# A change to a kernel

A Trainium2 kernel in raw Bass. Each change is traced through the code before it is run; then its result is given, and at the end why.

## The inputs

From the reference program:

~~~python
D_MODEL = 1024
BATCH = 1
SEQ = 256
DEPTH = 1
GRID_W = 64
CTX_LEN = 256
N_MIXERS = 2
CONV_WIDTH = 3
GLA_HEADS = 4
GLA_DK_TOT = D_MODEL // 2
GLA_DV_TOT = D_MODEL
GLA_DK = GLA_DK_TOT // GLA_HEADS
GLA_DV = GLA_DV_TOT // GLA_HEADS
GLA_GATE_RANK = 16
GLA_TAU = 16.0
GLA_CHUNK = 64
D_FF = -(-8 * D_MODEL // (3 * 256)) * 256
N_ADA = 6
EPS = 1e-6
DEPTH_2 = 2
D_FF_2 = 2816
N_NORMS = 6
HEAD_DIM = 64
CONV_CH = 512
CONV_K = 31
SWA_HQ = 8
SWA_HKV = 2
SWA_G = SWA_HQ // SWA_HKV
WINDOW = 128
BLK = 128
FOX_H = 16
AB_IN = 2 * CONV_CH + SWA_HQ * HEAD_DIM + 2 * SWA_HKV * HEAD_DIM
AB_OUT = CONV_CH + SWA_HQ * HEAD_DIM
FOX_IN = 3 * FOX_H * HEAD_DIM + FOX_H
FOX_OUT = FOX_H * HEAD_DIM
NEG = -1e30
_drawn_inputs = setup_inputs
def setup_inputs(seed=0):
    out = dict(first_inputs(seed))
    for name, value in second_inputs(seed + 1).items():
        if name != "x":
            out[name + "_2"] = value
    return out
def setup_inputs(seed=0):
    import zlib
    import numpy as np
    out = dict(_drawn_inputs(seed))
    spreads = {}
    factors = {'norm1_g': 3.016, 'norm2_g': 6.493, 'conv_ln_b_2': 2.976}
    for name, (base, spread) in spreads.items():
        noise = np.random.default_rng([zlib.crc32(name.encode()), seed]).standard_normal(out[name].shape)
        drawn = base * np.exp(spread * noise) if base else spread * noise
        out[name] = __import__('jax').numpy.asarray(drawn.astype(out[name].dtype))
    for name, factor in factors.items():
        out[name] = (out[name] * factor).astype(out[name].dtype)
    return out
~~~

## The kernel

This version passes the check below. Parts that the changes do not touch are left out, as marked.

~~~python
from contextlib import ExitStack
import concourse.bass as bass
from concourse import mybir
ALU = mybir.AluOpType
ACT = mybir.ActivationFunctionType
F32 = mybir.dt.float32
F32R = mybir.dt.float32r
AX_X = mybir.AxisListType.X
P = 128
SEQ = 256
TOKT = SEQ // P
D = 1024
KT = D // P
EPS = 1e-6
# ... lines 15 to 32 left out
CONV, FFN0, FFN1, AB, FFN2, FFN3, FOX, FFN4 = range(8)
UNITS = {CONV: 16, AB: 11, FOX: 16}
# ... lines 35 to 40 left out
C_CONVW, C_CB, C_LNG, C_LNB, C_PRE = 0, 24, 28, 32, 36
# ... lines 42 to 46 left out
HALF = D // 2
QUARTER = D // 4
# ... lines 49 to 53 left out
NORMED = (CONV, FFN0, AB, FOX)
FOLDED = (FFN1, FFN2, FFN3, FFN4)
# ... lines 56 to 63 left out
STAT_Y = 18
# ... lines 65 to 75 left out
def block_program(nc, out, **w):
# ... lines 77 to 85 left out
    def ffn_weights(s):
# ... lines 87 to 90 left out
        layer, half = {FFN1: (0, 0), FFN2: (0, 1), FFN3: (1, 0), FFN4: (1, 1)}[s]
# ... lines 92 to 94 left out
    def norm_row(layer, i):
        return w["norm_g_2"][layer, i:i + 1, :].to_broadcast([P, D])
    PRE_ROW = {FFN1: (0, 0), AB: (0, 2), FFN2: (0, 4), FFN3: (1, 0), FOX: (1, 2), FFN4: (1, 4)}
    POST_ROW = {FFN1: (0, 1), AB: (0, 3), FFN2: (0, 5), FFN3: (1, 1), FOX: (1, 3), FFN4: (1, 5)}
    with ExitStack() as ctx:
        def sb(name, shape, dt=F32):
            return ctx.enter_context(nc.sbuf_tensor(name, shape, dt))
        def sem(name):
            return ctx.enter_context(nc.semaphore(name))
        ps = ctx.enter_context(nc.psum_tensor("ps", [P, 8, 512], F32))
        raw = sb("raw", [P, NSLOT, SLOT])
        w_hi = sb("w_hi", [P, NSLOT, SLOT], F32R)
        w_lo = sb("w_lo", [P, NSLOT, SLOT], F32R)
        x = sb("x_sb", [P, TOKT, D])
        tmp = sb("tmp", [P, TOKT, D])
        xn = sb("xn", [P, TOKT, D])
        xT_hi = sb("xT_hi", [P, KT, SEQ], F32R)
        xT_lo = sb("xT_lo", [P, KT, SEQ], F32R)
        yT_hi = sb("yT_hi", [P, KT, SEQ], F32R)
        yT_lo = sb("yT_lo", [P, KT, SEQ], F32R)
        act_pair = sb("act_pair", [P, 2 * TOKT, FCH])
        sil = act_pair[:, 0:TOKT, :]
        hid = act_pair[:, TOKT:2 * TOKT, :]
        hT_hi = sb("hT_hi", [P, 2, SEQ], F32R)
        hT_lo = sb("hT_lo", [P, 2, SEQ], F32R)
        rows = sb("rows", [P, 4, D])
        ident = sb("ident", [P, P])
        ones = sb("ones", [P, P])
        upper = sb("upper", [P, P])
        par_rows = sb("par_rows", [P, 2, P])
        par = sb("par", [P, N_PAR])
        cw31 = sb("cw31", [P, P])
        mask32 = sb("mask32", [P, 32])
        cond = sb("cond", [P, KT])
        eps = sb("eps", [P, 1])
        warm = sb("warm", [P, 28])
        mod = sb("mod", [P, 2, KT])
        stat = sb("stat", [P, 3, 32])
        sinks = sb("sinks", [P, SWA_HQ])
        soft = sb("soft", [P, 8, 64])
        zf = sb("zf", [P, 8, 2 * FOX_H])
        zf_raw = sb("zf_raw", [P, KT, FOX_H])
        cT = sb("cT", [P, SEQ])
        arena = sb("arena", [P, 11776])
        def part(at, *shape):
            n = 1
            for k in shape:
                n *= k
            assert at + n <= 11776
            ap = arena[:, at:at + n]
            if len(shape) == 1:
                return ap
            names = "abcd"[:len(shape)]
            return ap.rearrange(f"p ({' '.join(names)}) -> p {' '.join(names)}",
                                **dict(zip(names[1:], shape[1:])))
        rows_flat = rows[:, :, :].rearrange("p r d -> p (r d)")
        quarter_raw = [[part(4096 * q + 2048 * a, 4, 2, QUARTER) for a in range(2)] for q in range(2)]
        quarter_raw.append([rows_flat[:, 2048 * a:2048 * a + 2048].rearrange("p (k s c) -> p k s c", k=4, s=2) for a in range(2)])
        quarter_raw.append([b[:, :, :].rearrange("p t (u s c) -> p (t u) s c", u=2, s=2) for b in (tmp, xn)])
        ada_v_raw = part(0, 2, 2, D)
        ada_p_raw = [part(4096, 2, D), xn[:, :, :]]
        ada_acc = part(6144, D)
        mod_raw = [ada_v_raw[:, 0, :, :], ada_v_raw[:, 1, :, :], rows[:, 2:4, :], tmp[:, :, :]]
        half_sum = act_pair[:, 0:TOKT, :].rearrange("p t c -> p (t c)")
        scale2_sum = act_pair[:, TOKT:2 * TOKT, :].rearrange("p t c -> p (t c)")
        cond_rows = part(11296, P)[0:KT, :]
        cond32 = part(11424, KT, 32)
        sel = part(11680, 3)
        gate_c = part(7168, CCT, SEQ)
        u_pad = part(8192, CCT, SEQ // GRID_W, GRID_W + 2)
        conv_acc = part(9248, CCT, SEQ)
        conv_y = part(10272, CCT, SEQ)
        xnT = part(9248, KT, SEQ)
        alibi = part(0, SWA_HQ, 384)
        rep = part(3072, 4, CCT, REP_W)
        sig = part(7616, TOKT, CONV_CH)
        acc31 = part(7616, CCT, SEQ)
        p_ab = part(8640, 2, 2, 384)
        pT_ab = part(10176, 2, 2, 384)
        ln_y = part(8640, TOKT, CONV_CH)
        ab_y = part(10176, CCT, SEQ)
        ab_rows = rows[:, 2:4, :].rearrange("p a d -> p (a d)")
# ... lines 177 to 181 left out
        tap_w = [b[:, :, :].rearrange("p t d -> p (t d)").rearrange("p (m g c) -> p m g c", m=TAPM // 2, g=CG)
                 for b in (xn, tmp)]
        q_fox = part(0, KT, SEQ)
        k_fox = part(2048, KT, SEQ)
        decay = part(4096, FOX_H, 384)
        zf_hi, zf_lo = [v[:, 4:8, :].rearrange("p k c -> p (k c)").rearrange("p (k c) -> p k c", k=KT) for v in (yT_hi, yT_lo)]
        zf_4 = part(7168, 4, SEQ)
        pT_fox = part(10240, 2, 2, 384)
        v_fox = tmp
        p_fox = xn[:, :, :].rearrange("p t d -> p (t d)")[:, 0:1536].rearrange(
            "p (b h s) -> p b h s", b=2, h=2)
        q_of = {AB: q_ab, FOX: q_fox}
        p_of = {AB: p_ab, FOX: p_fox}
        pT_of = {AB: pT_ab, FOX: pT_fox}
# ... lines 196 to 199 left out
        w_used = sem("w_used")
# ... lines 201 to 205 left out
        part_lo = sem("part_lo")
        xnT_first = sem("xnT_first")
        rest_landed = sem("rest_landed")
        half_ps = sem("half_ps")
        half_sb = sem("half_sb")
        mod_landed = [sem(f"mod_landed{i}") for i in range(4)]
        mod_sum_ps = sem("mod_sum_ps")
        mod_sum_sb = sem("mod_sum_sb")
        sum_cleared = sem("sum_cleared")
        sum_bias = sem("sum_bias")
        cond32_ok = sem("cond32_ok")
        mod_mid = sem("mod_mid")
        xnT_raw = sem("xnT_raw")
        mod_ps = sem("mod_ps")
        mod_ok = sem("mod_ok")
        xnT_ok = sem("xnT_ok")
        misc_landed = sem("misc_landed")
        consts = sem("consts")
        c_landed = sem("c_landed")
        c_ps = sem("c_ps")
        par_ps = sem("par_ps")
        par_ready = sem("par_ready")
        cond_ready = sem("cond_ready")
        ada_p_landed = [sem(f"ada_p_landed{i}") for i in range(2)]
        ada_p_bias = sem("ada_p_bias")
        ada_p_done = sem("ada_p_done")
        ada_ps = sem("ada_ps")
        ada_row_a = sem("ada_row_a")
        ada_row_v = sem("ada_row_v")
        tap_cleared = sem("tap_cleared")
        g2_row_landed = sem("g2_row_landed")
        y_tok0 = sem("y_tok0")
        y_sq = sem("y_sq")
        y_std = sem("y_std")
        y_rstd = sem("y_rstd")
        x_sq = sem("x_sq")
        x_std = sem("x_std")
        x_rstd = sem("x_rstd")
        x_mid = sem("x_mid")
        gained = sem("gained")
        gain_sq = sem("gain_sq")
        both_sq = sem("both_sq")
        gain_ok = sem("gain_ok")
        t_done = sem("t_done")
        x_new = sem("x_new")
        xn_done = sem("xn_done")
        xT_ps = sem("xT_ps")
        xT_hi_ok = sem("xT_hi_ok")
        xT_ok = sem("xT_ok")
        rows_landed = sem("rows_landed")
        out_landed = sem("out_landed")
        up_tok0 = sem("up_tok0")
        sil_done = sem("sil_done")
        hid_done = sem("hid_done")
        hT_ps = sem("hT_ps")
        hT_hi_ok = sem("hT_hi_ok")
        hT_ok = sem("hT_ok")
        evac_a = sem("evac_a")
        evac_v = sem("evac_v")
        pads = sem("pads")
        tap = sem("tap")
        tap_first = sem("tap_first")
        ada_p_part = sem("ada_p_part")
        a_tok0 = sem("a_tok0")
        glu_ps = sem("glu_ps")
        tap_w_ok = sem("tap_w_ok")
        rep_landed = sem("rep_landed")
        conv_pe = sem("conv_pe")
# ... lines 274 to 311 left out
        def weight_count(n):
            return n + 1
# ... lines 314 to 317 left out
        def y_unit(b):
            return BASE[b] + UNITS.get(b, FFN_UNITS) - 1
        first_item = {AB: 0, FOX: 4}
        out_kt = {AB: 4, FOX: 0}
# ... lines 322 to 329 left out
        def ffn_index(s):
            return (FFN0, FFN1, FFN2, FFN3, FFN4).index(s)
        block = ctx.enter_context(nc.Block())
        @block.sync
        def _(sp):
# ... lines 335 to 350 left out
            def load_rows(s):
# ... lines 352 to 354 left out
                post = w["final_g"].rearrange("(a d) -> a d", a=1).to_broadcast([P, D]) if s == FFN0 \
                    else norm_row(*POST_ROW[s])
                sp.dma_start(rows[:, 1, :], post).then_inc(rows_landed, 16)
                if s + 1 in NORMED:
                    sp.dma_start(rows[:, 0, :], norm_row(*PRE_ROW[s + 1])).then_inc(rows_landed, 16)
# ... lines 360 to 370 left out
            ada_1 = ada_w[:, :, 0:2 * D].rearrange("p k (s c) -> p k s c", s=2)
# ... lines 372 to 377 left out
            def load_mod(q):
# ... lines 379 to 383 left out
                sp.dma_start(mod_raw[q % 4], ada_w[:, k:k + 2, section * D:(section + 1) * D]).then_inc(mod_landed[q % 4], 16)
# ... lines 385 to 387 left out
            def load_conv(i):
                section, k0, half = conv_units[i]
                load(n + i, 0, columns(n + i, conv_in, k0, section * D + half * 512, 512))
            def load_conv_out(i):
                load(n + 12 + i, 0, pair_rows(n + 12 + i, conv_out, 2 * i))
            def load_part(i, a):
                section, k0, half = conv_units[i]
                dst, src = columns(n + i, conv_in, k0, section * D + half * 512, 512)[a]
# ... lines 396 to 422 left out
            sp.dma_start(rows[:, 0, :], w["norm2_g"].to_broadcast([P, D])).then_inc(g2_row_landed, 16)
# ... lines 424 to 435 left out
            sp.dma_start(zf_raw[:, :, :], fox_in[:, :, 3 * D:3 * D + FOX_H]).then_inc(misc_landed, 16)
            load_ffn(FFN0)
            load_ffn(FFN1)
# ... lines 439 to 463 left out
            n = BASE[FOX]
            for c0 in (2 * D, 2 * D + 512):
# ... lines 466 to 468 left out
            for c0 in range(0, D, 256):
                for section in (0, 1):
                    load(n, 0, columns(n, fox_in, 0, section * D + c0, 256, kts=8))
                    n += 1
            load_rows(FOX)
# ... lines 474 to 484 left out
        def _(pe):
# ... lines 486 to 494 left out
            def turn_x(s, t):
                if s in NORMED:
                    pe.wait_ge(xn_done, xn_count(s, t))
                for h in range(2):
                    if s == FFN1:
# ... lines 500 to 504 left out
                    for k in range(4):
                        tr = pe.transpose(ps[:, turn_bank(s, t, h), tok(k)], (xn if s in NORMED else x)[:, t, tok(4 * h + k)], ident[:, :])
# ... lines 507 to 525 left out
            def first_units(s, banks):
# ... lines 527 to 537 left out
                fresh_lo(s, n, 0, 1, banks[1]).then_inc(w_used, 1)
            def second_unit(s, bank):
                fresh_hi(s, BASE[s] + 1, 1, 1, bank)
                fresh_lo(s, BASE[s] + 1, 1, 1, bank).then_inc(w_used, 1)
# ... lines 542 to 553 left out
            def down_part(n, aT_hi, aT_lo, k0, t, first, last, j=0, ks=(0, 1)):
                hi, lo = unit(n, j)
                for k in ks:
                    for h in range(2):
                        c = slice(k * D + h * 512, k * D + (h + 1) * 512)
# ... lines 559 to 561 left out
            def ffn(s):
# ... lines 563 to 567 left out
                def chunk(n_a, j_hid, j, first):
# ... lines 569 to 571 left out
                    up_part(n_a, 0, 1, j).then_inc(w_used, 1)
                    turn_hid(s, j_hid)
                    up_part(n_a + 1, 4, 0, j).then_inc(up_tok0, 1)
                    up_part(n_a + 1, 4, 1, j).then_inc(w_used, 1)
                    pe.wait_ge(hT_ok, NCH * f + j_hid + 1)
                    down_part(n_a + 2, hT_hi, hT_lo, 0, 0, first, False, j)
                    down_part(n_a + 2, hT_hi, hT_lo, 0, 1, first, False, j).then_inc(w_used, 1)
# ... lines 579 to 588 left out
                up_part(last - 3, 0, 1).then_inc(w_used, 1)
                turn_hid(s, NCH - 2)
                up_part(last - 2, 4, 0).then_inc(up_tok0, 1)
                up_part(last - 2, 4, 1).then_inc(w_used, 1)
# ... lines 593 to 601 left out
                down_part(last, yT_hi, yT_lo, 0, 0, False, True).then_inc(y_tok0, 1)
                down_part(last - 1, hT_hi, hT_lo, 0, 1, False, False).then_inc(w_used, 1)
# ... lines 604 to 606 left out
                down_part(last, yT_hi, yT_lo, 0, 1, False, True, ks=(1,)).then_inc(w_used, 1)
                if s + 1 in NORMED:
                    keep_warm(WARM_NORMED)
            def channel_ks(i, bank, u, hi, lo, k):
# ... lines 611 to 615 left out
                if k == 3:
                    mm.then_inc(w_used, 1)
# ... lines 618 to 621 left out
            def channel_part(i, k):
# ... lines 623 to 625 left out
                if k == 3:
                    pe.wait_ge(raw_done, weight_count(i))
# ... lines 628 to 667 left out
            def pair_part(n, h, bank):
# ... lines 669 to 674 left out
                if h == 1:
                    mm.then_inc(w_used, 1)
# ... lines 677 to 717 left out
            for t in range(TOKT):
                pe.wait_ge(xn_done, t + 1)
                for k in range(KT):
                    tr = pe.transpose(ps[:, k // 2, (k % 2) * SEQ + t * P:(k % 2) * SEQ + (t + 1) * P], xn[:, t, tok(k)], ident[:, :])
# ... lines 722 to 774 left out
            for i, tk in ((0, 0), (0, 1), (1, 0), (1, 1), (2, 0), (3, 0), (2, 1), (3, 1)):
                pe.wait_ge(yT_ok, i // 2 + 1)
                mm = down_part(n + 12 + i, yT_hi, yT_lo, 2 * i, tk, i == 0, i == 3)
                if tk:
                    mm.then_inc(w_used, 1)
                elif i == 3:
                    mm.then_inc(y_tok0, 1)
# ... lines 782 to 789 left out
            ffn(FFN1)
# ... lines 791 to 795 left out
            token_part(n + 2, 0, 7, 1).then_inc(w_used, 1)
# ... lines 797 to 802 left out
            token_part(n + 3, 1, 7, 1).then_inc(w_used, 1)
# ... lines 804 to 811 left out
            mm.then_inc(w_used, 1)
# ... lines 813 to 868 left out
            down_part(n + 7, yT_hi, yT_lo, 4, 1, True, False).then_inc(w_used, 1)
            down_part(n + 8, yT_hi, yT_lo, 6, 1, False, False).then_inc(w_used, 1)
            pe.wait_ge(yT_ok, 3)
            down_part(n + 9, yT_hi, yT_lo, 0, 0, False, False)
            down_part(n + 10, yT_hi, yT_lo, 2, 0, False, True).then_inc(y_tok0, 1)
            down_part(n + 9, yT_hi, yT_lo, 0, 1, False, False).then_inc(w_used, 1)
            down_part(n + 10, yT_hi, yT_lo, 2, 1, False, True, ks=(0,))
            turn_x(FFN2, 0)
            down_part(n + 10, yT_hi, yT_lo, 2, 1, False, True, ks=(1,)).then_inc(w_used, 1)
            ffn(FFN2)
            ffn(FFN3)
            n = BASE[FOX]
            def value_part(u, t):
                mm = token_part(n + u, u % 2, 4 + 2 * (u // 2) + t, t)
                if t == 1:
                    mm.then_inc(w_used, 1)
# ... lines 885 to 899 left out
            first_units(FOX, (4, 5))
            pe.wait_ge(xT_ok, 4 * FOX + 4)
# ... lines 902 to 923 left out
            def out_part(u, t, ks=(0, 1)):
# ... lines 925 to 928 left out
                if t == 1:
                    mm.then_inc(w_used, 1)
                elif u == 15:
                    mm.then_inc(y_tok0, 1)
# ... lines 933 to 938 left out
            for i in range(FOX_H // 2):
                if i:
                    turn_probs(FOX, i - 1)
                pe.wait_ge(evac_a, EVAC_AB + 2 + 2 * (i // 2 + 1))
                scores(FOX, i)
                half(2 * i + 1)
                if i:
                    head_outputs(FOX, i - 1)
                half(2 * i + 2)
            turn_probs(FOX, 7)
            out_part(14, 1, ks=(0,))
            head_outputs(FOX, 7)
# ... lines 951 to 958 left out
        def _(act):
            warmed = [0]
            def warm_up(func):
                c = warmed[0]
                warmed[0] += 1
                act.activation(warm[:, c:c + 1], eps[:, 0:1], func)
            def split(n, j=0, wait_used=True):
                v = weight_count(n) - 1
                if n >= TOTAL:
                    return
                act.wait_ge(landed[slot_of(n)], landed_count(n) + 32 * j if isinstance(j, int) else j * 32 + landed_count(n))
                if not (isinstance(j, int) and v + NSLOT * j < NSLOT):
                    act.wait_ge(w_used, v - NSLOT + 1 + NSLOT * j)
                g = gain_column(n)
                if g is None:
                    act.activation(w_hi[:, slot_of(n), :], raw[:, slot_of(n), :], ACT.Copy).then_inc(hi_ready, 1)
                else:
                    for k in range(4):
                        c = slice(k * 512, (k + 1) * 512)
                        a = act.activation(w_hi[:, slot_of(n), c], raw[:, slot_of(n), c], ACT.Copy, scale=par[:, g + k:g + k + 1])
                    a.then_inc(hi_ready, 1)
            def quarter(n, k):
                if k == 0:
                    act.wait_ge(landed[slot_of(n)], landed_count(n))
                    act.wait_ge(w_used, weight_count(n) - NSLOT)
                g = gain_column(n)
                c = slice(k * 512, (k + 1) * 512)
                act.activation(w_hi[:, slot_of(n), c], raw[:, slot_of(n), c], ACT.Copy,
                               scale=1.0 if g is None else par[:, g + k:g + k + 1]).then_inc(hi_ready if k == 3 else hi_piece, 1)
            def square_root(c, src, junk, sq, std, count, less=0):
                act.activation(junk, src, ACT.Square, scale=D ** -0.5, accum_out=stat[:, 0, c:c + 1]).then_inc(sq, 1)
                act.wait_ge(sq, count - less)
                act.activation(stat[:, 1, c:c + 1], stat[:, 0, c:c + 1], ACT.Sqrt, bias=eps[:, 0:1]).then_inc(std, 1)
            def root_y(b, t):
                act.wait_ge(w_used if t else y_tok0, weight_count(y_unit(b)) if t else b + 1)
                e = 2 * (b - FFN1) + t
                square_root(STAT_Y + e, ps[:, 4 + 2 * t:6 + 2 * t, :].rearrange("p b n -> p (b n)"), xn[:, t, :],
                            y_sq, y_std, e + 1)
            def root_x(e, t):
                square_root(2 * e + t, x[:, t, :], (tmp if e else xn)[:, t, :], x_sq, x_std, 2 * e + t + 1, 2 if e > FINAL_EVENT else 0)
            def turned_hi(s, t):
                for h in range(2):
                    act.wait_ge(xT_ps, 4 * s + 2 * t + h + 1)
                    if s == FFN0:
                        for k in range(4):
                            a = act.activation(xT_hi[:, 4 * h + k, t * P:(t + 1) * P], ps[:, turn_bank(s, t, h), k * P:(k + 1) * P],
                                               ACT.Identity, bias=mod[:, 0, 4 * h + k:4 * h + k + 1])
                    else:
                        a = act.activation(xT_hi[:, 4 * h:4 * h + 4, t * P:(t + 1) * P],
                                           ps[:, turn_bank(s, t, h), :].rearrange("p (k c) -> p k c", k=4), ACT.Copy)
                    a.then_inc(xT_hi_ok, 1)
            def between(b, func=None):
                s = b + 1
                def before(t):
                    act.wait_ge(x_new, x_count(b, t, 1))
                    root_x(x_event(s), t)
                def after(t):
                    if b > FFN0:
                        root_y(b, t)
                def summed_square(t):
                    c = 2 * FINAL_EVENT + t
                    act.wait_ge(x_mid, 2 * t + 2)
                    act.activation(tmp[:, t, :], x[:, t, :], ACT.Square, scale=D ** -0.5,
                                   accum_out=stat[:, 0, c:c + 1]).then_inc(x_sq, 1)
                def gained_square(t):
                    c = 2 * x_event(s) + t
                    act.wait_ge(gained, t + 1)
                    act.wait_ge(x_sq, 2 * FINAL_EVENT + t + 1)
                    act.activation(tmp[:, t, :], xn[:, t, :], ACT.Square, scale=D ** -0.5,
                                   accum_out=stat[:, 0, c:c + 1]).then_inc(gain_sq, 1)
                n = BASE[s] + 1 if s < 8 else None
                if b == CONV:
# ... lines 1031 to 1049 left out
                elif s in FOLDED:
# ... lines 1051 to 1063 left out
                    else:
# ... lines 1065 to 1072 left out
                        act.activation(stat[:, 1, f:f + 2], stat[:, 0, f:f + 2], ACT.Sqrt, bias=eps[:, 0:1]).then_inc(x_std, 2)
                        act.wait_ge(both_sq, 1)
                        act.activation(stat[:, 1, c:c + 2], stat[:, 2, c:c + 2], ACT.Sqrt).then_inc(x_std, 2)
# ... lines 1076 to 1080 left out
            def ffn(s):
                f, n = ffn_index(s), BASE[s]
                v = weight_count(n)
                def gates(j):
                    for t in range(TOKT):
                        if t == 0:
                            act.wait_ge(up_tok0, NCH * f + 1 + j)
                        else:
                            act.wait_ge(w_used, v + 1 if isinstance(j, int) and j == 0 else v + 3 * j)
                        c = 2 * x_event(s) + t
                        act.activation(sil[:, t, :], ps[:, t, 0:FCH], ACT.Silu,
                                       scale=stat[:, 2, c:c + 1] if s in FOLDED else 1.0).then_inc(sil_done, 1)
# ... lines 1093 to 1109 left out
                def gate_row(h):
                    act.wait_ge(ada_ps, 4 + h)
                    act.activation(rows[:, 2, h * 512:(h + 1) * 512], ps[:, 3, :], ACT.Copy).then_inc(ada_row_a, 1)
# ... lines 1113 to 1118 left out
                warm_up(ACT.Sqrt)
# ... lines 1120 to 1123 left out
            act.dma_start(par_rows[C_B1:C_B1 + 16, 0, :], w["ada_b"][:, 0:2 * D].rearrange("l (r q) -> (l r) q", q=P)).then_inc(par_landed, 16)
# ... lines 1125 to 1128 left out
            warm_up(ACT.Sqrt)
# ... lines 1130 to 1144 left out
            def split_part(i, a):
                act.wait_ge((landed if a else part_landed)[slot_of(i)], 16 * (i // NSLOT + 1))
                if i >= NSLOT and a == 0:
                    act.wait_ge(w_used, weight_count(i) - NSLOT)
                c = slice(1024 * a, 1024 * a + 1024)
                act.activation(w_hi[:, slot_of(i), c], raw[:, slot_of(i), c], ACT.Copy).then_inc(hi_ready if a else part_hi, 1)
            def modulated_hi(b):
                act.wait_ge(mod_ok, b + 1)
                for k in (2 * b, 2 * b + 1):
                    a = act.activation(xT_hi[:, k, :], xnT[:, k, :], ACT.Identity, scale=mod[:, 1, k:k + 1], bias=mod[:, 0, k:k + 1])
# ... lines 1155 to 1177 left out
            def gate_out(h):
                act.wait_ge(w_used, weight_count(n + (7 if h else 3)))
# ... lines 1180 to 1183 left out
            def middle_taps(h):
                act.wait_ge(evac_v, 3 if h else 1)
                for c in range(CCT):
                    wt = C_CONVW + KT + 4 * h + c
                    act.activation(conv_acc[:, c, :].rearrange("p (r c) -> p r c", r=4), u_pad[:, c, :, 1:1 + GRID_W], ACT.Copy,
                                   scale=par[:, wt:wt + 1]).then_inc(tap_first, 1)
# ... lines 1190 to 1210 left out
            act.activation(rows[:, 1, :], ps[:, 0:2, :].rearrange("p b n -> p (b n)"), ACT.Copy).then_inc(ada_row_a, 1)
            act.wait_ge(ada_ps, 3)
            act.activation(mod[:, 0, :], ps[:, 2, 0:KT], ACT.Copy).then_inc(ada_row_a, 1)
            def exps(s, i):
# ... lines 1215 to 1217 left out
                for b in range(2):
                    for g in range(2):
                        a = c + 2 * b + g
                        d = p_of[s][:, i % 2, g, 0:P] if b == 0 else p_of[s][:, i % 2, g, P:3 * P]
                        e = act.activation(d, d, ACT.Exp, bias=soft[:, 1, a:a + 1], accum_out=soft[:, 3, a:a + 1])
# ... lines 1223 to 1234 left out
            ffn(FFN1)
            between(FFN1, ACT.Sigmoid)
# ... lines 1237 to 1241 left out
            def conv_out(c):
                act.wait_ge(conv_pe, 2 * (c // 2) + 2)
                act.activation(acc31[:, c, :], ps[:, 6 + c // 2, (c % 2) * SEQ:(c % 2 + 1) * SEQ], ACT.Identity,
                               bias=par[:, C_CB + c:C_CB + c + 1]).then_inc(conv_done, 1)
            def queries_out(u):
                act.wait_ge(w_used, weight_count(n + u))
# ... lines 1248 to 1251 left out
            act.wait_ge(w_used, weight_count(n + 1))
# ... lines 1253 to 1260 left out
            act.wait_ge(w_used, weight_count(n + 4))
# ... lines 1262 to 1288 left out
            warm_up(ACT.Sqrt)
            for t in range(TOKT):
                act.wait_ge(ln_stat, t + 1)
                act.activation(zf[:, 7, 8 * t + 2:8 * t + 3], zf[:, 7, 8 * t + 1:8 * t + 2], ACT.Sqrt, bias=eps[:, 0:1]).then_inc(ln_std, 1)
# ... lines 1293 to 1297 left out
            for c in range(CCT):
                a = act.activation(ab_y[:, c, :], ps[:, 6 + c // 2, (c % 2) * SEQ:(c % 2 + 1) * SEQ], ACT.Silu,
                                   scale=par[:, C_LNG + c:C_LNG + c + 1], bias=par[:, C_LNB + c:C_LNB + c + 1])
# ... lines 1301 to 1303 left out
            warm_up(ACT.Sqrt)
# ... lines 1305 to 1311 left out
            n = BASE[FOX]
            act.wait_ge(zf_p, 1)
            act.activation(zf_4[:, 0, :], ps[:, 0, 0:SEQ], ACT.Identity, bias=par[:, C_BF:C_BF + 1]).then_inc(zf_a, 1)
# ... lines 1315 to 1317 left out
            act.activation(zf_4[:, 2, :], zf_4[:, 2, :], ACT.Ln, bias=1.0).then_inc(zf_e, 1)
            def distances(i):
                act.wait_ge(d_ps, i + 1)
                for g in range(2):
                    h = 2 * i + g
                    src = ps[:, g, 0:SEQ]
                    act.activation(decay[:, h, 0:P], src[:, 0:P], ACT.Identity, bias=zf[:, 6, h:h + 1])
                    a = act.activation(decay[:, h, P:3 * P], src, ACT.Identity, bias=zf[:, 6, 16 + h:17 + h])
                a.then_inc(d_raw_a, 1)
            def values_out(h):
                act.wait_ge(w_used, weight_count(n + 2 * h + 1))
                act.activation(v_fox[:, :, h * 512:(h + 1) * 512], ps[:, 4 + 2 * h:6 + 2 * h, :], ACT.Copy).then_inc(evac_a, 1)
            def heads_out(u):
                act.wait_ge(w_used, weight_count(n + u))
# ... lines 1332 to 1339 left out
            act.activation(zf[:, 6, :], ps[:, 0, SEQ:SEQ + 2 * FOX_H], ACT.Copy, scale=-1.0).then_inc(zf_a, 1)
# ... lines 1341 to 1349 left out
            for i in range(FOX_H // 2):
                if i < 7:
                    heads_out(5 + i)
                if i:
                    probs_out(FOX, i - 1)
                split(n + 8 + i)
                exps(FOX, i)
                if i:
                    outputs_hi(FOX, i - 1)
            warm_up(ACT.Sqrt)
            probs_out(FOX, 7)
            split(n + 16)
            outputs_hi(FOX, 7)
            between(FOX, ACT.Silu)
# ... lines 1364 to 1366 left out
        def _(dve):
# ... lines 1368 to 1372 left out
            def split(n, j=0):
                if n >= TOTAL:
                    return
                dve.wait_ge(hi_ready, weight_count(n) + NSLOT * j)
# ... lines 1377 to 1380 left out
                else:
                    for k in range(4):
                        c = slice(k * 512, (k + 1) * 512)
                        o = dve.scalar_tensor_tensor(w_lo[:, slot_of(n), c], raw[:, slot_of(n), c], par[:, g + k:g + k + 1],
                                                     w_hi[:, slot_of(n), c].bitcast(F32), ALU.mult, ALU.subtract)
                    o.then_inc(raw_done, 1)
            def split_piece(n, pieces):
                if n >= TOTAL:
                    return
                g = gain_column(n)
                for k in pieces:
                    if k == 3:
                        dve.wait_ge(hi_ready, weight_count(n))
                    else:
                        dve.wait_ge(hi_piece, 3 * LATE.index(n) + k + 1)
                    c = slice(k * 512, (k + 1) * 512)
                    lo, v, hi = w_lo[:, slot_of(n), c], raw[:, slot_of(n), c], w_hi[:, slot_of(n), c].bitcast(F32)
                    if g is None:
                        o = dve.tensor_tensor(lo, v, hi, ALU.subtract)
                    else:
                        o = dve.scalar_tensor_tensor(lo, v, par[:, g + k:g + k + 1], hi, ALU.mult, ALU.subtract)
                    if k == 3:
                        o.then_inc(raw_done, 1)
            def reciprocal_root(c, std, rstd, count):
                dve.wait_ge(std, count)
                dve.reciprocal(stat[:, 2, c:c + 1], stat[:, 1, c:c + 1]).then_inc(rstd, 1)
                dve.wait_ge(rstd, count)
                return stat[:, 2, c:c + 1]
            def rms_x(e, t):
                return reciprocal_root(2 * e + t, x_std, x_rstd, 2 * e + t + 1)
            def output(t):
                return ps[:, 4 + 2 * t:6 + 2 * t, :].rearrange("p b n -> p (b n)")
# ... lines 1413 to 1427 stand in the diff
                    o = dve.scalar_tensor_tensor(x[:, t, c], tmp[:, t, c], scale, x[:, t, c], ALU.mult, ALU.add)
                    o.then_inc(x_mid if b == FFN0 else x_new, 1)
            def joined_roots():
                c, f = 2 * x_event(FFN1), 2 * FINAL_EVENT
                dve.wait_ge(x_sq, f + 2)
                dve.wait_ge(gain_sq, 2)
                link(dve.tensor_scalar(stat[:, 1, c:c + 2], stat[:, 0, f:f + 2], EPS, EPS * EPS, ALU.mult, ALU.add))
                dve.tensor_tensor(stat[:, 2, c:c + 2], stat[:, 1, c:c + 2], stat[:, 0, c:c + 2], ALU.add).then_inc(both_sq, 1)
                dve.wait_ge(x_std, f + 2)
                dve.reciprocal(stat[:, 2, f:f + 2], stat[:, 1, f:f + 2]).then_inc(x_rstd, 2)
                dve.wait_ge(x_std, c + 2)
                dve.reciprocal(stat[:, 2, c:c + 2], stat[:, 1, c:c + 2]).then_inc(x_rstd, 2)
            def final_x(t):
                f = 2 * FINAL_EVENT + t
                for h in range(2):
                    c = slice(h * 512, (h + 1) * 512)
                    dve.tensor_scalar(x[:, t, c], xn[:, t, c], stat[:, 2, f:f + 1], None, ALU.mult).then_inc(x_new, 1)
            def norm_x(s, t):
                r = rms_x(x_event(s), t)
                dve.scalar_tensor_tensor(xn[:, t, :], x[:, t, :], r, rows[:, 0, :], ALU.mult, ALU.mult).then_inc(xn_done, 1)
            def turned_lo(s, t):
                for h in range(2):
                    at = xT_lo[:, 4 * h:4 * h + 4, t * P:(t + 1) * P]
                    dve.wait_ge(xT_hi_ok, 4 * s + 2 * t + h + 1)
                    if s == FFN0:
                        for k in range(4 * h, 4 * h + 4):
                            o = dve.scalar_tensor_tensor(xT_lo[:, k, t * P:(t + 1) * P], ps[:, turn_bank(s, t, h), (k % 4) * P:(k % 4 + 1) * P],
                                                         mod[:, 0, k:k + 1], xT_hi[:, k, t * P:(t + 1) * P].bitcast(F32),
                                                         ALU.add, ALU.subtract)
                        o.then_inc(xT_ok, 1)
                        continue
# ... lines 1459 to 1507 left out
            def ffn(s):
                f, n = ffn_index(s), BASE[s]
                def hidden(j):
                    for t in range(TOKT):
                        dve.wait_ge(sil_done, 2 * NCH * f + t + 1 + 2 * j)
                        up = ps[:, t, FCH:2 * FCH]
                        if s in FOLDED:
                            c = 2 * x_event(s) + t
                            o = dve.scalar_tensor_tensor(hid[:, t, :], up, stat[:, 2, c:c + 1], sil[:, t, :], ALU.mult, ALU.mult)
                        else:
                            o = dve.tensor_tensor(hid[:, t, :], up, sil[:, t, :], ALU.mult)
# ... lines 1519 to 1531 left out
                if s == FFN1:
# ... lines 1533 to 1543 left out
            for t in range(TOKT):
                dve.tensor_scalar(xn[:, t, :], x[:, t, :], rms_x(0, t), None, ALU.mult).then_inc(xn_done, 1)
            def modulation(q):
# ... lines 1547 to 1549 left out
                dve.tensor_tensor(mod[:, :, c], sums, par[:, C_B1:C_B1 + 16].rearrange("p (s c) -> p s c", s=2)[:, :, c],
                                  ALU.add).then_inc(mod_mid, 1)
                dve.wait_ge(mod_mid, q + 1)
                dve.scalar_tensor_tensor(mod[:, 1, c], mod[:, 1, c], 1.0, par[:, C_G1 + 2 * q:C_G1 + 2 * q + 2],
                                         ALU.add, ALU.mult).then_inc(mod_ok, 1)
                dve.wait_ge(mod_ok, q + 1)
            def modulated_lo(b):
                fresh = soft[:, :, :].rearrange("p a b -> p (a b)").rearrange("p (k c) -> p k c", k=2)
                for i, k in enumerate((2 * b, 2 * b + 1)):
                    o = dve.tensor_scalar(fresh[:, i, :], xnT[:, k, :], mod[:, 1, k:k + 1], mod[:, 0, k:k + 1], ALU.mult, ALU.add)
# ... lines 1560 to 1566 left out
            def split_part(i, a, ks=(0, 1)):
                if a:
                    dve.wait_ge(hi_ready, weight_count(i))
                else:
                    dve.wait_ge(part_hi, weight_count(i))
# ... lines 1572 to 1601 left out
            def u_out(h):
                dve.wait_ge(w_used, weight_count(n + (9 if h else 4)))
                dve.wait_ge(evac_a, h + 1)
                for b in range(2):
                    u = dve.tensor_tensor(u_pad[:, 2 * b:2 * b + 2, :, 1:GRID_W + 1],
                                          ps[:, 2 + b, :].rearrange("p (a r c) -> p a r c", a=2, r=4),
                                          gate_c[:, 2 * b:2 * b + 2, :].rearrange("p a (r c) -> p a r c", r=4), ALU.mult)
                u.then_inc(evac_v, 1)
            def outer_taps(h):
                for i, tp in ((0, 0), (1, 2)):
                    for c in range(CCT):
# ... lines 1613 to 1618 left out
                        dve.scalar_tensor_tensor(o, u_pad[:, c, :, tp:tp + GRID_W], par[:, wt:wt + 1], o, ALU.mult, ALU.add).then_inc(tap, 1)
            def conv_out(h):
                dve.wait_ge(w_used, weight_count(n + (11 if h else 5)))
# ... lines 1622 to 1624 left out
                dve.tensor_tensor(conv_y.rearrange("p a b -> p (a b)"), ps[:, 4:6, :].rearrange("p b n -> p (b n)"),
                                  conv_acc.rearrange("p a b -> p (a b)"), ALU.mult).then_inc(evac_v, 1)
# ... lines 1627 to 1630 left out
            def section_sum(i, acc):
                dve.wait_ge(sum_bias, 64)
                dve.wait_ge(mod_sum_ps, 4 * i + 4)
                dve.tensor_tensor(acc, ps[:, 0, :], acc, ALU.add).then_inc(mod_sum_sb, 1)
            def ada_add(q):
                if q == 0:
                    dve.wait_ge(ada_p_bias, 16)
                dve.wait_ge(ada_p_landed[q % 2], 16 * (q // 2 + 1))
                for i in range(2):
                    k = 2 * q + i
                    dve.wait_ge(ada_p_part, k)
                    o = dve.scalar_tensor_tensor(ada_acc, ada_p_raw[q % 2][:, i, :], cond[:, k:k + 1], ada_acc, ALU.mult, ALU.add)
                    o.then_inc(ada_p_part, 1)
            dve.wait_ge(pads, 1)
            split(n + 6)
            u_out(0)
            split(n + 7)
            outer_taps(0)
            split(n + 8)
            conv_out(0)
            conv_lo(0)
            split(n + 9)
            ada_add(0)
            section_sum(0, scale2_sum)
            ada_add(1)
            split(n + 10)
            dve.wait_ge(ada_ps, 1)
            dve.wait_ge(g2_row_landed, 16)
            dve.scalar_tensor_tensor(rows[:, 0, :], ps[:, 0:2, :].rearrange("p b n -> p (b n)"), 1.0, rows[:, 0, :],
                                     ALU.add, ALU.mult).then_inc(ada_row_v, 1)
            split(n + 11)
# ... lines 1662 to 1670 stand in the diff
            split(n + 15)
            section_sum(1, half_sum)
            split(n + 16)
            dve.wait_ge(ada_row_v, 1)
            dve.wait_ge(ada_row_a, 1)
            between(CONV)
            def scaled(s, i, bias, sink=None):
                item = first_item[s] + i
                c = 4 * item
                p = p_of[s]
                dve.wait_ge(s_ps, item + 1)
                dve.scalar_tensor_tensor(p[:, i % 2, :, :], ps[:, item_bank(i):item_bank(i) + 2, 0:384], DH ** -0.5, bias,
                                         ALU.mult, ALU.add).then_inc(s_sb, 1)
                dve.wait_ge(s_sb, item + 1)
                for b in range(2):
                    d = p[:, i % 2, :, 0:P] if b == 0 else p[:, i % 2, :, P:3 * P]
                    mx = dve.tensor_reduce(soft[:, 0, c + 2 * b:c + 2 * b + 2], d, AX_X, ALU.max)
                    if b == 1:
                        link(mx)
                if sink is not None:
                    link(dve.tensor_tensor(soft[:, 4, c:c + 4].rearrange("p (b g) -> p b g", b=2),
                                           soft[:, 0, c:c + 4].rearrange("p (b g) -> p b g", b=2), sink, ALU.max))
                    link(dve.tensor_tensor(soft[:, 2, c:c + 4].rearrange("p (b g) -> p b g", b=2), sink,
                                           soft[:, 4, c:c + 4].rearrange("p (b g) -> p b g", b=2), ALU.subtract))
                dve.tensor_scalar(soft[:, 1, c:c + 4], soft[:, 0 if sink is None else 4, c:c + 4], -1.0, None,
                                  ALU.mult).then_inc(m_ok, 1)
            def normed(s, i):
                item = first_item[s] + i
                c = 4 * item
                dve.wait_ge(e_done, item + 1)
                z = soft[:, 3, c:c + 4]
                if s == AB:
                    link(dve.tensor_tensor(soft[:, 6, c:c + 4], z, soft[:, 5, c:c + 4], ALU.add))
                    z = soft[:, 6, c:c + 4]
                link(dve.reciprocal(soft[:, 7, c:c + 4], z))
                for b in range(2):
                    for g in range(2):
                        d = p_of[s][:, i % 2, g, 0:P] if b == 0 else p_of[s][:, i % 2, g, P:3 * P]
                        a = c + 2 * b + g
                        q = dve.tensor_scalar(d, d, soft[:, 7, a:a + 1], None, ALU.mult)
# ... lines 1711 to 1718 left out
            for g in (0, 4):
                o = dve.tensor_tensor(par[:, C_PRE + g:C_PRE + g + 4], par[:, C_PRE + g:C_PRE + g + 4],
                                      par[:, C_FG + g:C_FG + g + 4], ALU.mult)
# ... lines 1722 to 1725 left out
            ffn(FFN1)
            between(FFN1)
            n = BASE[AB]
            def glu(t):
                dve.tensor_tensor(sig.rearrange("p a b -> p (a b)")[:, t * 512:(t + 1) * 512], ps[:, 6 + t, :],
                                  sig.rearrange("p a b -> p (a b)")[:, t * 512:(t + 1) * 512], ALU.mult).then_inc(evac_v, 1)
# ... lines 1732 to 1737 left out
            dve.wait_ge(w_used, weight_count(n + 3))
# ... lines 1739 to 1770 left out
            for t in range(TOKT):
                dve.tensor_scalar(ln_y[:, t, :], ps[:, 6 + t, :], zf[:, 7, 8 * t:8 * t + 1], zf[:, 7, 8 * t + 3:8 * t + 4],
                                  ALU.subtract, ALU.mult).then_inc(ln_out, 1)
# ... lines 1774 to 1783 left out
            n = BASE[FOX]
            dve.wait_ge(zf_a, 1)
            dve.scalar_tensor_tensor(zf_4[:, 1, :], zf_4[:, 0, :], -1.0, zf_4[:, 0, :], ALU.mult, ALU.min).then_inc(zf_z, 1)
# ... lines 1787 to 1789 left out
            dve.tensor_tensor_scan(cT[:, :], zf_4[:, 2, :], zf_4[:, 3, :], 0.0, ALU.add, ALU.subtract).then_inc(zf_v, 1)
            def distances(i):
                dve.wait_ge(d_ps, i + 1)
                for g in range(2):
                    h = 2 * i + g
                    src = ps[:, 2 + g, 0:SEQ]
                    dve.tensor_scalar(decay[:, h, 0:P], src[:, 0:P], zf[:, 6, h:h + 1], None, ALU.add)
                    o = dve.tensor_scalar(decay[:, h, P:3 * P], src, zf[:, 6, 16 + h:17 + h], None, ALU.add)
# ... lines 1798 to 1807 left out
            for i in range(FOX_H // 2):
                if i:
                    probs_out(FOX, i - 1)
                dve.wait_ge(d_ok, i + 1)
                scaled(FOX, i, decay[:, 2 * i:2 * i + 2, :])
                split(n + 8 + i)
                normed(FOX, i)
                if i:
                    outputs_lo(FOX, i - 1)
            probs_out(FOX, 7)
            outputs_lo(FOX, 7)
            split(n + 16)
            between(FOX)
# ... lines 1821 to 1823 left out
        def _(pool):
# ... lines 1825 to 1829 left out
            pool.memset(eps[:, :], EPS)
# ... lines 1831 to 1838 left out
            link(pool.tensor_tensor(sel[:, 0:2], ident[:, 0:64:32], ident[:, 64:P:32], ALU.add))
            link(pool.memset(cond32[:, :, :], 0.0))
            pool.tensor_tensor(sel[:, 2:3], sel[:, 0:1], sel[:, 1:2], ALU.add)
# ... lines 1842 to 1854 left out
            def sum_rows(acc, section):
                for h in range(2):
                    pool.dma_start(acc[32 * h:32 * h + 1, :],
                                   w["ada_b"][:, section * D + h * HALF:section * D + (h + 1) * HALF]).then_inc(sum_bias, 16)
# ... lines 1859 to 1865 left out
            def load_ada_p(q):
                c0, k = ADA_P[q // ADA_CH] * D, 2 * (q % ADA_CH)
                pool.dma_start(ada_p_slot(q), ada_w[:, k:k + 2, c0:c0 + D]).then_inc(ada_p_landed[q % 2], 16)
            def ada_p_slot(q):
                return ada_v_raw[:, 1, :, :] if q >= ADA_CH and q % 2 else ada_p_raw[q % 2]
            def ada_p_chunk(q):
                pool.wait_ge(ada_p_landed[q % 2], 16 * (q // 2 + 1))
                for i in range(2):
                    k = 2 * (q % ADA_CH) + i
                    a = ada_p_slot(q)[:, i, :]
                    link(pool.tensor_scalar(a, a, cond[:, k:k + 1], None, ALU.mult))
                    o = pool.tensor_tensor(ada_acc, a, ada_acc, ALU.add)
# ... lines 1878 to 1882 left out
            def ada_p_section(i):
                link(pool.memset(ada_acc, 0.0))
                pool.dma_start(ada_acc[0:1, :], w["ada_b"][:, ADA_P[i] * D:(ADA_P[i] + 1) * D]).then_inc(ada_p_bias, 16)
# ... lines 1886 to 1906 left out
            for t in range(TOKT):
                pool.wait_ge(x_mid, 2 * t + 2)
                pool.tensor_tensor(xn[:, t, :], x[:, t, :], rows[:, 1, :], ALU.mult).then_inc(gained, 1)
            pool.wait_ge(ada_ps, 5)
            pool.wait_ge(x_rstd, 2 * x_event(FFN1) + 2)
# ... lines 1912 to 1918 left out
            for h in range(SWA_HQ):
                slope = 2.0 ** (-8.0 * (h + 1) / SWA_HQ)
                b0, b1 = alibi[:, h, 0:P], alibi[:, h, P:3 * P]
                link(pool.tensor_scalar(alibi[:, h, :], dist, -slope, None, ALU.mult))
# ... lines 1923 to 1930 left out
            pool.wait_ge(raw_done, weight_count(BASE[AB] + 6))
            cw = cw31[:, :].rearrange("p (m g) -> p m g", m=TAPM)
            for h in range(2):
                o = pool.tensor_tensor(tap_w[h].rearrange("p m g c -> p (m g) c"),
                                       cw[:, 4 * h:4 * h + 4, :].rearrange("p m (g o) -> p (m g) o", o=1).to_broadcast([P, 4 * CG, 32]),
                                       mask32[:, :].rearrange("p (o c) -> p o c", o=1).to_broadcast([P, 4 * CG, 32]), ALU.mult)
# ... lines 1937 to 1947 left out
def kernel(**inputs):
# ... lines 1949 to 1957 left out
    out = nc.dram_tensor("out", (1, SEQ, D), F32, kind="ExternalOutput").ap()
# ... lines 1959 to 1961 left out
~~~

## The check

Each version is built for the chip and then run in the instruction-level simulator with its race detector on. The run must end, and the outputs must be finite and agree with the reference within bounds. A version can fail by a data race, a semaphore race, a deadlock, NaN or inf, wrong values, a read of memory that it has not written, or a refusal by the build. The simulator fills memory that was never written with NaN and refuses most reads of bytes that still belong to an earlier tile. The race detector takes semaphore waits and drains, with what follows from them, as order. Queue order serves between TensorE's matmuls and transposes, except in the row-tile case below; on another engine it does not order a compute instruction's write after an earlier compute instruction's read, whatever the distance. It also counts as data races, when nothing orders them, two engines on one PSUM bank and 32-partition quadrant, reads included; two matmuls from different row tiles of one tiling mode into one bank and quadrant; and two Pool instructions in which different Q7 cores both read or both write the same 16 partitions, the cores being counted from each operand's start partition. A wait on an engine's compute instruction covers its earlier compute instructions. Most reads of SBUF or PSUM bytes last written under another tensor's name are refused, padding included.

## Change 1, to the kernel above

~~~diff
--- before.py
+++ after.py
@@ -1413,15 +1413,14 @@
             def residual(b, t):
                 if b == FFN0:
                     dve.wait_ge(ada_row_a, 4)
+                dve.wait_ge(w_used if t else y_tok0, weight_count(y_unit(b)) if t else b + 1)
+                scale = 1.0
                 if b <= FFN0:
-                    dve.wait_ge(w_used if t else y_tok0, weight_count(y_unit(b)) if t else b + 1)
                     dve.tensor_tensor(tmp[:, t, :], output(t), rows[:, 2 if b else 1, :], ALU.mult).then_inc(t_done, 1)
-                    scale = 1.0
                 else:
-                    e = 2 * (b - FFN1) + t
-                    r = reciprocal_root(STAT_Y + e, y_std, y_rstd, e + 1)
-                    dve.scalar_tensor_tensor(tmp[:, t, :], output(t), r, rows[:, 1, :], ALU.mult, ALU.mult).then_inc(t_done, 1)
-                    scale = 1.0 if b in (AB, FOX) else 0.5
+                    part = 1.0 if b in (AB, FOX) else 0.5
+                    dve.scalar_tensor_tensor(tmp[:, t, :], output(t), part, rows[:, 1, :], ALU.mult, ALU.mult).then_inc(t_done, 1)
+                    scale = reciprocal_root(STAT_Y + 2 * (b - FFN1) + t, y_std, y_rstd, 2 * (b - FFN1) + t + 1)
                 dve.wait_ge(t_done, 2 * b + t + 1)
                 for h in range(2):
                     c = slice(h * 512, (h + 1) * 512)
@@ -1662,9 +1661,9 @@
             u_out(1)
             split(n + 12)
             outer_taps(1)
+            ada_add(2)
             split(n + 13)
             conv_out(1)
-            ada_add(2)
             conv_lo(1)
             split(n + 14)
             ada_add(3)
~~~

### Trace

1. The diff, hunk by hunk.
- Hunk 1a: `dve.wait_ge(w_used if t else y_tok0, ...)` and `scale = 1.0` move above the branch, so the wait now runs for every `b`.
- Hunk 1b, `b > FFN0`: the `scalar_tensor_tensor` into `tmp[:, t, :]` takes the constant `part` instead of `r`; `reciprocal_root` moves after it and becomes `scale`. Touches `output(t)` (PSUM banks 4+2t, 5+2t), `rows[:, 1, :]`, `tmp`, `stat`, `y_std`, `y_rstd`, `t_done`.
- Hunk 2: `ada_add(2)` moves from after `conv_out(1)` to before `split(n + 13)`. Touches `ada_acc`, `ada_p_raw[0]`, `ada_p_landed[0]`, `ada_p_part`.

2. Arithmetic. Before: tmp = y·r·g, x += part·tmp. After: tmp = y·part·g, x += r·tmp. The product is the same up to rounding. The name `part` is local to `residual`, which never calls the arena helper. An immediate with a PSUM `in0` already appears in `scalar_tensor_tensor(rows[:, 0, :], ps[:, 0:2, :]..., 1.0, ...)`; the moved read has one PSUM tensor input and a 4-byte SBUF output. `scale` is an fp32 pointer scalar `stat[:, 2, c:c + 1]`, written by `dve.reciprocal` and followed by `dve.wait_ge(rstd, count)` before the add into `x`. That read is ordered.

3. Counts. `e = 2 * (b - FFN1) + t`: FFN1 (b=2) gives e=0,1, columns 18,19, counts 1,2; FFN2 (b=4) gives e=4,5; FFN4 (b=7) gives e=10,11, columns 28,29, inside 32. These match `square_root(STAT_Y + e, ..., y_sq, y_std, e + 1)` in `root_y`. `t_done` still rises once per call: waits 5,6 for b=2 and 15,16 for b=7.

4. Is VectorE's read ordered after TensorE's write? The hoisted wait is the one `root_y` uses: `act.wait_ge(w_used if t else y_tok0, weight_count(y_unit(b)) if t else b + 1)`. For b=2, t=0 both wait for `y_tok0 >= 3`, raised by `down_part(last, yT_hi, yT_lo, 0, 0, False, True).then_inc(y_tok0, 1)`. It is attached to a matmul, so the write of the token-0 banks is complete. It adds no deadlock, since the old `y_std` wait already implied it. For CONV and FFN0 the instruction sequence is unchanged.

5. Who else reads `output(t)`? `root_y` passes `ps[:, 4 + 2 * t:6 + 2 * t, :]` as `src`, and `square_root` issues `act.activation(junk, src, ACT.Square, ..., accum_out=stat[:, 0, c:c + 1]).then_inc(sq, 1)`. That is a ScalarE read of the same two banks on all 128 partitions: banks 4,5 for t=0, banks 6,7 for t=1.

6. What ordered the two reads before? ScalarE ran Square, `act.wait_ge(sq, count - less)`, then Sqrt with `.then_inc(std, 1)`. VectorE ran `dve.wait_ge(std, count)` inside `reciprocal_root` ahead of its PSUM read. So the VectorE read came after the Square had completed.

7. What orders them now? For b=2, t=0 VectorE waits for `y_tok0 >= 3` and reads banks 4,5 at once; `dve.wait_ge(y_std, 1)` comes only afterwards. ScalarE is released by the same increment and reads banks 4,5. Neither engine waits on the other between that increment and its read. The calls of `residual` and `after(t)` are left out. The constants show that `residual(b, t)` was the consumer of `y_std` at `e + 1`, and for t=1 the earlier wait at count 1 covers only the Square of banks 4,5, not of 6,7. The Trainium skill, page "PSUM — Partial Sum Buffer", states that two engines on one bank and quadrant collide even when both only read, ScalarE against VectorE included. The check counts exactly this as a data race. It repeats for every b from 2 to 7.

8. The write to `tmp[:, t, :]` also loses the cover of `y_std`. `root_x` writes `tmp` as junk on ScalarE when `e` is nonzero. The chain through `x_std`, `hid_done` and TensorE to `y_tok0` plausibly covers it, but those lines are left out; it could only add a race of the same kind.

9. Hunk 2. `ada_add(2)` waits for `ada_p_landed[0] >= 32`, then `ada_p_part >= 4` and `>= 5`; `ada_add(0)` and `ada_add(1)` raised it to 4 earlier in both versions, and `ada_add(3)` still follows. It touches arena 4096–6144 and 6144–7168. `conv_out(1)` touches `conv_acc` from 9248 and `conv_y` from 10272, and `split` touches the weight slots, so the swapped instructions share no bytes. Could the earlier wait deadlock? The load `load_ada_p(2)` would have to wait on `split(n + 13)` or `conv_out(1)`. Its waits stand in lines left out; the printed lines tie slot 0 only to `ada_add(0)`, which precedes.

10. Weighing. Hunk 2 shows no fault in the printed lines. Hunk 1 removes the only printed order between ScalarE's Square and VectorE's read of `output(t)`. The missing order holds on every schedule, so the detector should report it at the first normed residual, FFN1 token 0, banks 4 and 5. The forecast is a PSUM bank conflict between the two readers.

Verdict before the run: it fails with a data race (chance of passing: 4 in 100).

### Result

The version failed with a data race.

~~~text
PsumBankConflict: PSUM bank conflict (core 0): Activation READ(ps) and the earlier DVE READ(ps) both use PSUM bank 4, partitions 0-31, and nothing orders them: the earlier instruction is DVE instruction #344 and engine Activation is only synchronized with DVE instructions through #342.
Prior Instruction I-6438 : DVE TensorScalarPtr wait:S[y_tok0]>=3 out=[dt.float32@tmp_set:[[2048, 128], [1, 1024]]] in=[dt.float32@ps_set+2048:[[4096, 128], [1, 1024]], 0.5, dt.float32@rows_set+1024:[[4096, 128], [1, 1024]]] op0=AluOpType.mult reverse0=False op1=AluOpType.mult reverse1=False apply_transpose=False is_tensor_scalar_addr=False is_scalar_tensor_tensor=True is_tensor_tensor_scan=False negate_second_output=False  update:S[t_done]++1
Current Instruction I-5335 : ACT Activation wait:S[y_tok0]>=3 out=[dt.float32@xn_set:[[2048, 128], [1, 1024]], dt.float32@stat_set+18:[[96, 128], [1, 1]]] in=[dt.float32@ps_set+2048:[[4096, 128], [1, 1024]], 0, 0.03125, 0] func=ActivationFunctionType.Square  update:S[y_sq]++1
~~~

## Trying a fix

Step 7 found it: I-6438 is the hoisted multiply, I-5335 the Square of `root_y`, both released by `y_tok0` at 3 and reading bank 4. The repair must order the multiply after the Square: a wait on `y_sq`, leaving the `y_std` wait where the change put it.

~~~diff
--- before.py
+++ after.py
@@ -1420,4 +1420,5 @@
                 else:
                     part = 1.0 if b in (AB, FOX) else 0.5
+                    dve.wait_ge(y_sq, 2 * (b - FFN1) + t + 1)
                     dve.scalar_tensor_tensor(tmp[:, t, :], output(t), part, rows[:, 1, :], ALU.mult, ALU.mult).then_inc(t_done, 1)
                     scale = reciprocal_root(STAT_Y + 2 * (b - FFN1) + t, y_std, y_rstd, 2 * (b - FFN1) + t + 1)
~~~

The Square raises `y_sq` to `e + 1`, so the count matches for every normed block and both tokens. A wait on it also covers ScalarE's earlier junk writes into `tmp`. ScalarE needs nothing from this `residual` call before that Square, so a deadlock is unlikely. The remaining risk is a left-out consumer of `t_done` that relied on the Sqrt having finished, or a later fault hidden by this one. Both seem small. Chance of passing: 93 in 100.

The patched version passed the check.

The pass confirms that the `y_sq` wait orders the two reads in the simulator; the patched version was not run on a chip. It cures the fault for every `b` from FFN1 on. The multiply gives up its overlap with the Square and may still run beside the Sqrt. That ScalarE needs nothing from the call before its Square rested on left-out lines. The moved `ada_add(2)` passed only together with this hunk.

## Why change 1 failed

The deciding rule comes from the Trainium skill, page "PSUM — Partial Sum Buffer": two engines must not access one bank and quadrant at once, even if both only read. Before the change, `dve.wait_ge(std, count)` kept VectorE's read behind ScalarE's Square, since Sqrt follows `act.wait_ge(sq, count - less)`.

A chip would likely be harmed too (not run): that page reports status 1004 and mostly wrong data for colliding readers, and one increment releases both reads.

The trace in hindsight. Step 7 decided it, on steps 5 and 6. Its repeat for `b` up to 7 was not shown by the failing run, which stopped at FFN1, and the calls it assumes are left out.

Step 9 has one false phrase: "tie slot 0 only to `ada_add(0)`". Pool's `ada_p_chunk` also reads and rewrites `ada_p_raw[0]` for even `q` through `ada_p_slot`, though its calls are left out. Its "share no bytes" rested partly on left-out lines of `conv_out`. The patched version keeps the moved `ada_add(2)`, which settles the deadlock doubt in the simulator.

Step 8 guessed at an unseen chain and stays open: the patched version writes `tmp` behind the `y_sq` wait on ScalarE, which covers its earlier instructions, so it does not test that gap.

To carry over. When a PSUM read is moved ahead of a wait on another engine's statistic, check whether that wait also kept two engines' reads of the same bank and quadrant apart. A shared wait on the producing matmul orders each reader after TensorE, not after the other reader.
